# A change to a kernel

A Trainium2 kernel in raw Bass. Each change is traced through the code before it is run; then its result is given, and at the end why.

## The inputs

From the reference program:

~~~python
D_MODEL = 1024
BATCH = 1
SEQ = 512
DEPTH = 2
GRID_W = 64
CTX_LEN = 256
HEAD_DIM = 64
ROPE_THETA = 10000.0
Q_BLOCK = 128
RMS_EPS = 1e-6
H_A = 8
NOPE_A = 64
ROPE_A = 32
V_A = 64
Q_LORA = 384
KV_LORA = 256
H_B = 8
KV_B = 2
G_B = H_B // KV_B
AB_IN = Q_LORA + KV_LORA + ROPE_A + H_B * HEAD_DIM + 2 * KV_B * HEAD_DIM
AB_OUT = H_A * V_A + H_B * HEAD_DIM
H_C = 16
WIN_R = 8
WIN_C = 16
C_WIDTH = H_C * HEAD_DIM
N_GROUPS = 4
EXPERTS_PER_GROUP = 8
N_EXPERTS = N_GROUPS * EXPERTS_PER_GROUP
TOP_K = 2
D_EXPERT = 512
MOE_BLOCK = 128
N_EVEN = (DEPTH + 1) // 2
N_ODD = DEPTH // 2
RET_HEADS = 4
RET_HEAD_DIM = 128
RET_CHUNK = 128
DSA_HEADS = 8
DSA_HEAD_DIM = 64
DSA_PATTERNS = ((128, 1), (512, 4), (2048, 16))
DSA_BLOCK = 128
T5_BUCKETS = 32
T5_MAX_DIST = 2048
MLSTM_HEADS = 4
MLSTM_HEAD_DIM = 256
MLSTM_CHUNK = 128
MLSTM_CONV = 4
D_FF = 2816
FFN_CONV = 3
LN_EPS = 1e-5
DEEPNORM_ALPHA = (2.0 * DEPTH) ** 0.25
DEEPNORM_BETA = (8.0 * DEPTH) ** -0.25
N_ODD_2 = DEPTH // 2
def setup_inputs(seed=0):
    out = dict(first_inputs(seed))
    for name, value in second_inputs(seed + 1).items():
        if name != "x":
            out[name + "_2"] = value
    return out
def setup_inputs(seed=0):
    import zlib
    import numpy as np
    out = dict(_drawn_inputs(seed))
    spreads = {}
    factors = {'norm_mix': 2.919,
     'mla_q_norm': 5.634,
     'mla_kv_norm': 3.095,
     'gqa_q_norm': 6.619,
     'gqa_k_norm': 6.248,
     'na_rpb': 8.0,
     'moe_b_rg': 8.0,
     'moe_b_re': 4.073,
     'rel_bias_2': 6.45,
     'odd_conv_w_2': 5.348,
     'ffn_conv_b_2': 8.0}
    for name, (base, spread) in spreads.items():
        noise = np.random.default_rng([zlib.crc32(name.encode()), seed]).standard_normal(out[name].shape)
        drawn = base * np.exp(spread * noise) if base else spread * noise
        out[name] = __import__('jax').numpy.asarray(drawn.astype(out[name].dtype))
    for name, factor in factors.items():
        out[name] = (out[name] * factor).astype(out[name].dtype)
    return out
~~~

## The kernel

This version passes the check below. Parts that the changes do not touch are left out, as marked.

~~~python
import math
from contextlib import ExitStack
import numpy as np
import concourse.bass as bass
from concourse import mybir
F32 = mybir.dt.float32
F32R = mybir.dt.float32r
I32 = mybir.dt.int32
ACT = mybir.ActivationFunctionType
ALU = mybir.AluOpType
AX = mybir.AxisListType
PART = 128
BANK = 512
D = 1024
DC = D // PART
CTX, SEQ = 256, 512
TOK = CTX + SEQ
CTX_T, SEQ_T, TOK_T = CTX // PART, SEQ // PART, TOK // PART
LAT = slice(CTX, TOK)
DEPTH = 2
GRID_W = 64
ROWS = SEQ // GRID_W
H_A, NOPE_A, ROPE_A, V_A, Q_LORA, KV_LORA = 8, 64, 32, 64, 384, 256
QK_A = NOPE_A + ROPE_A
H_B, KV_B, HEAD = 8, 2, 64
# ... lines 26 to 29 left out
N_GROUPS, PER_GROUP, N_EXPERTS, D_EXPERT = 4, 8, 32, 512
EC = D_EXPERT // PART
SLOTS = 128
RET_H, RET_D = 4, 128
DSA_H = 8
T5_BUCKETS, T5_MAX = 32, 2048
DSA_PATTERNS = ((128, 1), (512, 4), (2048, 16))
ML_H, ML_D, ML_CONV = 4, 256, 4
# ... lines 38 to 120 left out
class NormJob:
    def __init__(self, n, src, dst, gain, bias, sums, size, gated=None):
        self.gated = gated
        self.n, self.src, self.dst, self.gain, self.bias, self.sums, self.inv_n = n, src, dst, gain, bias, sums, 1.0 / size
class Load:
    def __init__(self, slot, source, ring, after):
        self.slot, self.source, self.ring, self.after = slot, source, ring, after
class Ready:
    def __init__(self, ahead):
        self.ahead, self.ring, self.after = ahead, None, None
class Product:
    def __init__(self, operands, shape, take, load, engine, finish):
        self.operands, self.shape, self.take, self.load, self.engine, self.finish = operands, shape, take, load, engine, finish
class Ahead:
    def __init__(self, P, pieces):
        P.ahead_loads += len(pieces)
        self.pieces, self.arrived, self.into = pieces, 16 * P.ahead_loads, P.ahead_in
    def start(self, sp):
        for slot, source in self.pieces:
# ... lines 140 to 148 stand in the diff
    def __call__(self, ins):
        self.n += 1
        ins.then_inc(self.sem, 1)
        self.eng.wait_ge(self.sem, self.n)
def scope(nc, ctx, tag):
    sems = []
    def release():
        for s in sems:
# ... lines 157 to 159 left out
    def sb(name, shape, dt=F32):
        return ctx.enter_context(nc.sbuf_tensor(f"{tag}_{name}", shape, dt))
    def ps(name, shape):
        return ctx.enter_context(nc.psum_tensor(f"{tag}_{name}", shape, F32))
    def sem(name):
        sems.append(nc.alloc_semaphore(f"{tag}_{name}"))
        return sems[-1]
    return sb, ps, sem
def load_stage(nc, A, K, P):
    with ExitStack() as ctx:
        sb, ps, sem = scope(nc, ctx, "load")
        tokens = sb("tokens", [PART, TOK_T, D])
        rows = sb("rows", [PART, len(PARAM_BLOCKS), PART])
        turned = [ps(f"turned{n}", [PART, 4, PART]) for n in range(4)]
        const_in, tokens_in, rows_in = sem("const_in"), sem("tokens_in"), sem("rows_in")
        turned_ready, act_done, dve_done = sem("turned_ready"), sem("act_done"), sem("dve_done")
# ... lines 176 to 180 left out
        def _(sp):
            nonlocal n_const
            for name, tile in (("ident", P.ident), ("ones", P.ones), ("half_ones", P.half_ones)):
                sp.dma_start(tile[:], K[name]).then_inc(const_in, 16)
                n_const += 16
            sp.dma_start(tokens[:, 0:CTX_T, :], A["ctx"][0].rearrange("(t p) d -> p t d", p=PART)).then_inc(tokens_in, 16)
            sp.dma_start(tokens[:, CTX_T:, :], A["x"][0].rearrange("(t p) d -> p t d", p=PART)).then_inc(tokens_in, 16)
# ... lines 188 to 201 left out
        def take(n):
            if n < TOK_T * 2:
                t, half = n // 2, n % 2
                return P.x[:, half * 4:half * 4 + 4, t * PART:(t + 1) * PART], turned[n % 4][:]
            b = n - TOK_T * 2
            return P.cols[:, b * PART:b * PART + used[b]], turned[n % 4][:, 0, 0:used[b]]
        last_param = n_turns - len(PARAM_BLOCKS)
        @block.scalar
        def _(act):
            nonlocal n_rows
            for b, entries in enumerate(PARAM_BLOCKS):
                r = 0
                for name, n in entries:
                    if name.startswith("gqa"):
                        for half in (0, HEAD):
                            act.dma_start(rows[r:r + 1, b, half:half + HEAD], A[name]).then_inc(rows_in, 16)
# ... lines 218 to 222 left out
            for n in range(0, n_turns, 2):
                act.wait_ge(turned_ready, n + 1)
                out, got = take(n)
                nc.scalar.activation(out, got, ACT.Copy).then_inc(act_done, 1)
# ... lines 227 to 263 left out
        sb, ps, sem = scope(nc, ctx, "ada")
# ... lines 265 to 267 left out
        turned = [ps(f"turned{l}", [PART, BANK])[:, 0:12 * DC].rearrange("p (c w) -> p c w", w=2) for l in range(DEPTH)]
        slab_in = [sem(f"slab_in{s}") for s in range(SLOTS_IN)]
        acc_ready, acc_taken, turned_ready, biased, scaled = (
            sem(n) for n in ("acc_ready", "acc_taken", "turned_ready", "biased", "scaled"))
# ... lines 272 to 321 left out
def norm_stage(nc, P, tag, jobs, eps, center=False, ahead=None):
    C = max(len(j.src) for j in jobs)
    with ExitStack() as ctx:
        sb, ps, sem = scope(nc, ctx, tag)
# ... lines 326 to 334 left out
        first = np.cumsum([0] + [len(j.src) for j in jobs]).tolist()
# ... lines 336 to 395 left out
        src=[P.x[:, c, t] for c in range(DC)],
        dst=[P.h[:, c, t] for c in range(DC)],
        gain=[P.scale[:, l, which, c, w:w + 1] for c in range(DC)],
        bias=[P.mod[:, l, 3 * which * DC + c, w:w + 1] for c in range(DC)],
# ... lines 400 to 403 left out
HALF_SLAB = BANK // 2
# ... lines 405 to 407 left out
    def __init__(self, slab, operands, shape, take, engine=None, finish=None):
        self.slab, self.operands, self.shape, self.take, self.engine, self.finish = slab, operands, shape, take, engine, finish
def split_stage(nc, P, tag, x, slabs, products, first, engines=("act", "dve"), banks=8):
    n_x = x.shape[-1]
    with ExitStack() as ctx:
        sb, ps, sem = scope(nc, ctx, tag)
# ... lines 414 to 422 left out
        turn = [engine_of[:n].count(e) for n, e in enumerate(engine_of)]
# ... lines 424 to 499 left out
def product_stage(nc, P, tag, loads, products, engines=("act", "dve"), banks=8, ahead=None):
    with ExitStack() as ctx:
        sb, ps, sem = scope(nc, ctx, tag)
# ... lines 503 to 510 left out
        turn = [engine_of[:n].count(e) for n, e in enumerate(engine_of)]
# ... lines 512 to 557 left out
        if "dve" in engines:
            @block.vector
            def _(dve):
                link = Link(dve, step)
                for n, p in enumerate(products):
                    if engine_of[n] == "dve":
                        dve.wait_ge(ready, n + 1)
                        p.take("dve", result(n), link).then_inc(taken["dve"], 1)
def copy_to(nc, dst, scale=None):
    def take(engine, result, link):
        if engine == "act":
            return nc.scalar.activation(dst, result, ACT.Copy, scale=1.0 if scale is None else scale)
        if scale is None:
            return nc.vector.tensor_copy(dst, result)
        return nc.vector.tensor_scalar(dst, result, scale, None, ALU.mult)
    return take
def activated(nc, dst, func):
    def take(engine, result, link):
        return nc.scalar.activation(dst, result, func)
    return take
def add_scaled(nc, x, gate):
    def take(engine, result, link):
        return nc.vector.scalar_tensor_tensor(x, result, gate, x, ALU.mult, ALU.add)
    return take
def add_deep(nc, x):
    def take(engine, result, link):
        return nc.vector.scalar_tensor_tensor(x, x, ALPHA, result, ALU.mult, ALU.add)
    return take
def load(slot, source, ring=0, after=None):
    return Load(slot, source, ring, after)
def product(operands, shape, take, load=0, engine=None, finish=None):
# ... lines 589 to 593 left out
def rope_stage(nc, P, tag, K, items, spread=None, also=None):
    with ExitStack() as ctx:
        sb, ps, sem = scope(nc, ctx, tag)
# ... lines 597 to 599 left out
        turned = [ps(f"turned{n}", [PART, BANK]) for n in range(2)]
# ... lines 601 to 621 left out
        def _(dve):
            dve.wait_ge(tables_in, 32 * len(kinds))
            for n, (x, p0, rows, kind) in enumerate(items):
# ... lines 625 to 628 left out
                nc.vector.tensor_tensor(by_sin[n % 2][r, :], turned[n % 2][r, :], sin, ALU.mult).then_inc(parts, 1)
                dve.wait_ge(parts, 2 * n + 2)
                nc.vector.tensor_tensor(x, by_cos[n % 2][r, :], by_sin[n % 2][r, :], ALU.add).then_inc(rotated, 1)
        if spread:
            @block.scalar
            def _(act):
                act.wait_ge(rotated, len(items))
                for src, dst in spread:
                    nc.scalar.activation(dst, src, ACT.Copy).then_inc(copied, 1)
class HeadPairs:
    def __init__(self, rows, halves, pairs, sources, keys, out, bias=None):
        self.rows, self.halves, self.pairs, self.sources, self.keys, self.out, self.bias = rows, halves, pairs, sources, keys, out, bias
        self.before = 0
        self.q = None
    def own(self, s):
# ... lines 644 to 664 stand in the diff
        for r, run in enumerate(runs):
# ... lines 666 to 675 stand in the diff
        scores = [ps(f"scores{n}", [PART, 2 * BANK]) for n in range(2)]
        turned = ps("turned", [PART, 2 * BANK])
        mixed = [ps(f"mixed{n}", [PART, BANK]) for n in range(2)]
# ... lines 679 to 691 stand in the diff
                queries, values = run.sources(i, s)
                sp.dma_start(run.q[s][run.own(s), :], queries).then_inc(staged[s], 16)
# ... lines 694 to 700 stand in the diff
                    for s in range(2):
                        stage_head(run, 0, s)
                    if ahead is not None:
                        ahead.start(sp)
                else:
                    stage_pair(run, 0)
                if run.pairs > 1:
                    with sp.Fori(1, run.pairs) as i:
# ... lines 709 to 835 stand in the diff
                            nc.vector.tensor_copy(dst, raw).then_inc(biased_ready, 1)
                        elif len(table.shape) == 3:
                            r = table.shape[1]
                            nc.vector.tensor_tensor(dst.rearrange("p (r c) -> p r c", r=r), raw.rearrange("p (r c) -> p r c", r=r),
# ... lines 840 to 864 stand in the diff
                        nc.vector.memset(run.q[s][run.own(1 - s), :], 0.0).then_inc(cleared, 1)
                    else:
                        dve.sem_inc(cleared, 1)
            find_top(runs[0], 0, 0)
            find_top(runs[0], 0, 1)
            each_turn(dve, runs, body)
def latent_mixer(nc, A, K, P, first, ahead):
    with ExitStack() as ctx:
        sb, _, _ = scope(nc, ctx, "l0")
# ... lines 874 to 880 left out
        with ExitStack() as low:
# ... lines 882 to 885 left out
            with ExitStack() as wide_in:
# ... lines 887 to 891 left out
                heads, at_q = H_B // KV_B, Q_LORA + KV_LORA + ROPE_A
# ... lines 893 to 930 left out
            with ExitStack() as up:
# ... lines 932 to 947 left out
                wv = wkv[:].rearrange("p c (h e) -> p c h e", h=H_A)
                for t in range(TOK_T):
                    products.append(product([(ckv[:, c, t * PART:(t + 1) * PART], wv[:, c, :, NOPE_A:]) for c in range(KVC)],
                                            (0, PART, H_A * V_A), copy_to(nc, va[:, t, :]), 1))
                product_stage(nc, P, "ab_up", loads, products)
            items = [(kr[NOPE_A:QK_A, LAT], NOPE_A, ROPE_A, "a")]
            items += [(qa[:, h, LAT], 0, QK_A, "a") for h in range(H_A)]
            items += [(gq[:, c, LAT], 0, PART, "b") for c in range(H_B // 2)]
# ... lines 956 to 978 stand in the diff
        slot, cols = raw_slab(P, n), slice(n * HALF_SLAB, (n + 1) * HALF_SLAB)
        return [(slot[:, 0:rows_a // PART, :], rows_of(w[0:rows_a, cols]))] + [
            (slot[k * HEAD:(k + 1) * HEAD, rows_a // PART:, :], rows_b[k, :, :, cols]) for k in range(KV_B)]
    return [pieces(n) for n in range(D // HALF_SLAB)]
def out_stage(nc, P, tag, slabs, o, spans, take, first):
    products = []
    for j in range(DC):
        slab, at = divmod(j * PART, HALF_SLAB)
# ... lines 987 to 989 left out
    split_stage(nc, P, tag, o, slabs, products, first, engines=("dve",))
# ... lines 991 to 993 left out
def expert_stage(nc, A, K, P, l, first_tok):
    n_tok = TOK - first_tok
    NT = n_tok // PART
# ... lines 997 to 1000 left out
    with ExitStack() as ctx:
        sb, _, sem = scope(nc, ctx, tag)
# ... lines 1003 to 1015 left out
        def route():
            with ExitStack() as ctx:
# ... lines 1018 to 1023 left out
                turned = [ps(f"turned{n}", [PART, D]) for n in range(2)]
# ... lines 1025 to 1033 left out
                before = sb("before", [PART, NT + 1, N_EXPERTS])
# ... lines 1035 to 1039 left out
                top = sb("top", [PART, 3, NT])
# ... lines 1041 to 1043 left out
                group_mass, gap, share = sb("group_mass", [PART, NT]), sb("gap", [PART, NT]), sb("share", [PART, 3, NT])
                rank, turn, place, block_of, more = (sb(n, [PART, 2, NT]) for n in ("rank", "turn", "place", "block_of", "more"))
# ... lines 1046 to 1052 left out
                consts_in, turned_ready, rows_act = sem("consts_in"), sem("turned_ready"), sem("rows_act")
# ... lines 1054 to 1080 left out
                    def turn(t):
                        at = first_tok + t * PART
                        if t >= 2:
                            pe.wait_ge(rows_act, 2 * t - 2)
                        for c in range(DC):
                            last = nc.tensor.transpose(turned[t % 2][:, c * PART:(c + 1) * PART], P.h[:, c, at:at + PART], P.ident[:])
                        last.then_inc(turned_ready, 1)
# ... lines 1088 to 1229 left out
                turned_ready, feats_act, feats_dve = sem("turned_ready"), sem("feats_act"), sem("feats_dve")
# ... lines 1231 to 1459 left out
                    def mix(t):
                        dve.wait_ge(weighted, t + 1)
                        nc.vector.scalar_tensor_tensor(mixed[t % 2][:], picked[t][1], weight[:, t, 1:2], mixed[t % 2][:],
                                                       ALU.mult, ALU.add).then_inc(mixed_ready, 1)
# ... lines 1464 to 1484 left out
def window_tables(nc, A, K, P, tag, rpb_cols, heads, table):
    H = heads.stop - heads.start
    J = REL_R - 1
    PER = 4
    with ExitStack() as ctx:
        sb, ps, sem = scope(nc, ctx, tag)
# ... lines 1491 to 1518 left out
def neighbourhood_mixer(nc, A, K, P, q, first, ahead):
    with ExitStack() as ctx:
        sb, _, _ = scope(nc, ctx, "na")
# ... lines 1522 to 1524 left out
        for n in range(3 * D // HALF_SLAB):
            part, at = divmod(n, D // HALF_SLAB)
# ... lines 1527 to 1537 left out
        with ExitStack() as low:
# ... lines 1539 to 1541 left out
            turned = [ps(f"turned{odd}", [PART, BANK]) for odd in range(2)]
            raw_in, cleared, turned_ready, taken = sem("raw_in"), sem("cleared"), sem("turned_ready"), sem("taken")
# ... lines 1544 to 1548 left out
            def _(pe):
                pe.wait_ge(raw_in, 16)
                for odd in range(2):
                    for n in range(2):
                        last = nc.tensor.matmul(turned[odd][odd * GRID_W:odd * GRID_W + REL_C, n * ROWS_IN:(n + 1) * ROWS_IN], raw[:, n, :],
                                                P.ident[0:ROWS_IN, 0:ROWS_IN], start=True, stop=True)
                    last.then_inc(turned_ready, 1)
            @block.vector
            def _(dve):
                nc.vector.memset(rpb_cols[:], 0.0).then_inc(cleared, 1)
                dve.wait_ge(cleared, 1)
                for odd in range(2):
                    dve.wait_ge(turned_ready, odd + 1)
# ... lines 1562 to 1568 stand in the diff
                sb, _, _ = scope(nc, low, f"win{part}")
                table = sb("table", [PART, GRID_W, HALF, REL_R - 1])
                window_tables(nc, A, K, P, f"tab{part}", rpb_cols, slice(part * HALF, (part + 1) * HALF), table)
                pair0 = part * HALF // 2
                def source(i, s):
                    return (q[s * HEAD:(s + 1) * HEAD, bass.ds(i + pair0, 1), :],
# ... lines 1575 to 1587 stand in the diff
                            gain=[gain(c) for c in range(DC)], bias=None if bias is None else [bias(c) for c in range(DC)],
                    sums=P.ones, size=D)]
def final_norm(nc, P, ahead):
    at = P.col["norm_final"]
    norm_stage(nc, P, "final", lat_norm_job(P, lambda c: P.cols[:, at + c:at + c + 1], None), 0, ahead=ahead)
def layer_norm(nc, P, l, which, ahead):
    g, b = (P.col[n] + (2 * l + which) * DC for n in ("ln_g_2", "ln_b_2"))
    norm_stage(nc, P, f"ln{l}{which}", lat_norm_job(P, lambda c: P.cols[:, g + c:g + c + 1], lambda c: P.cols[:, b + c:b + c + 1]),
               1, center=True, ahead=ahead)
def retention_stage(nc, K, P, q, k, v, y):
    with ExitStack() as ctx:
        sb, ps, sem = scope(nc, ctx, "ret")
        decay = sb("decay", [PART, RET_H, SEQ])
        weighted = [sb(f"weighted{n}", [PART, SEQ]) for n in range(2)]
        scores = [ps(f"scores{n}", [PART, BANK]) for n in range(2)]
        acc = [ps(f"acc{n}", [PART, BANK]) for n in range(2)]
        decay_in, scores_ready, weighted_ready, acc_ready, taken = (
            sem(n) for n in ("decay_in", "scores_ready", "weighted_ready", "acc_ready", "taken"))
# ... lines 1606 to 1611 left out
        def _(pe):
            def score(n):
# ... lines 1614 to 1616 left out
                nc.tensor.matmul(scores[n % 2][:, b * PART:], k[:, h, b * PART:(b + 1) * PART], q[:, h, b * PART:],
                                 start=True, stop=True).then_inc(scores_ready, 1)
# ... lines 1619 to 1630 left out
        def _(dve):
            dve.wait_ge(decay_in, 16)
            for n in range(N):
                h, b = divmod(n, SEQ_T)
                dve.wait_ge(scores_ready, n + 1)
# ... lines 1636 to 1640 left out
        def _(act):
            for h in range(RET_H):
                act.wait_ge(acc_ready, (h + 1) * SEQ_T)
                nc.scalar.activation(y[:, h, :], acc[h % 2][:], ACT.Copy).then_inc(taken, 1)
def distance_tables(nc, A, K, P, table):
    SPAN = SEQ + PART
    with ExitStack() as ctx:
        sb, ps, sem = scope(nc, ctx, "dist")
        by_bucket, seen = sb("by_bucket", [PART, SPAN]), sb("seen", [PART, SEQ])
        bias, bias_wide = sb("bias", [PART, DSA_H]), sb("bias_wide", [PART, DSA_H, PART])
        rows = [sb(f"rows{n}", [PART, SPAN]) for n in range(2)]
        acc = [ps(f"acc{n}", [PART, 2, BANK]) for n in range(2)]
        ins, widened, acc_ready, rows_ready, added = (sem(n) for n in ("ins", "widened", "acc_ready", "rows_ready", "added"))
# ... lines 1654 to 1658 left out
        def _(sp):
            sp.wait_ge(cleared, 1)
            sp.dma_start(bias[0:T5_BUCKETS, :], A["rel_bias_2"]).then_inc(ins, 16)
            sp.dma_start(by_bucket[:], K["by_bucket"]).then_inc(ins, 16)
            sp.dma_start(seen[:], K["seen"]).then_inc(ins, 16)
# ... lines 1664 to 1681 left out
        def _(dve):
            nc.vector.memset(bias[:], 0.0).then_inc(cleared, 1)
            dve.wait_ge(ins, 48)
            nc.vector.tensor_copy(bias_wide[:], bias[:].unsqueeze(2).to_broadcast([PART, DSA_H, PART])).then_inc(widened, 1)
# ... lines 1686 to 1690 left out
            dve.wait_ge(back, 16 * DSA_H)
            nc.vector.tensor_tensor(table[:], table[:], seen[:].unsqueeze(1).to_broadcast([PART, DSA_H, SEQ]), ALU.add).then_inc(added, 1)
def even_mixer(nc, A, K, P, first, ahead):
    with ExitStack() as ctx:
        sb, _, _ = scope(nc, ctx, "even")
# ... lines 1696 to 1701 left out
        PER = RET_H * RET_D // HALF_SLAB
        for n in range(7 * PER):
            part, at = divmod(n, PER)
# ... lines 1705 to 1712 left out
        with ExitStack() as low:
            sb, _, _ = scope(nc, low, "even_y")
            y = sb("y", [PART, RET_H, SEQ])
            retention_stage(nc, K, P, qk[:, 0:RET_H, :], qk[:, RET_H:, :], v, y)
            jobs = [NormJob(n=SEQ, src=[y[:, h, :]], dst=[y[:, h, :]], gain=[P.ones[:, 0:1]], bias=None, sums=P.ones, size=RET_D,
                            gated=([g[:, h, :]], [P.o[:, h, LAT]])) for h in range(RET_H)]
            norm_stage(nc, P, "head_norm", jobs, 1, center=True)
        with ExitStack() as low:
# ... lines 1721 to 1736 stand in the diff
        return P.cols[:, at:at + 1]
    def take(engine, result, link):
        ins = nc.vector.tensor_scalar(y, result, tap(0), None, ALU.mult)
        for back in range(1, ML_CONV):
            link(ins)
            ins = nc.vector.scalar_tensor_tensor(y[:, back:], result[:, 0:SEQ - back], tap(back), y[:, back:], ALU.mult, ALU.add)
        return ins
    return take
def memory_gates(nc, A, K, P, raw_i, raw_f, key_log, minus_top, floor):
    with ExitStack() as ctx:
        sb, ps, sem = scope(nc, ctx, "gates")
        bias_i, bias_f = sb("bias_i", [ML_H, 1]), sb("bias_f", [ML_H, 1])
        row = sb("row", [ML_H, ML_H, PART])
        log_f, minus, low, tail, run, u, g, f_g = (sb(n, [ML_H, SEQ]) for n in ("log_f", "minus", "low", "tail", "run", "u", "g", "f_g"))
        ones = sb("ones", [ML_H, SEQ])
        spread = [ps(f"spread{n}", [PART, BANK]) for n in range(4)]
        turned = ps("turned", [PART, SEQ_T, ML_H])
        ins, step, tail_ready, tail_done, gates_ready = (sem(n) for n in ("ins", "step", "tail_ready", "tail_done", "gates_ready"))
        turned_ready, spread_ready, taken_top, taken_floor, taken_u = (
            sem(n) for n in ("turned_ready", "spread_ready", "taken_top", "taken_floor", "taken_u"))
        block = ctx.enter_context(nc.Block())
        @block.sync
        def _(sp):
            sp.dma_start(bias_i[:], A["odd_gate_b_2"][0, 0:ML_H].rearrange("(p a) -> p a", a=1)).then_inc(ins, 16)
            sp.dma_start(bias_f[:], A["odd_gate_b_2"][0, ML_H:].rearrange("(p a) -> p a", a=1)).then_inc(ins, 16)
            sp.dma_start(row[:], K["row"]).then_inc(ins, 16)
        @block.vector
        def _(dve):
# ... lines 1765 to 1767 left out
            dve.wait_ge(ins, 48)
# ... lines 1769 to 1779 left out
            dve.wait_ge(turned_ready, 1)
            V.tensor_copy(key_log[:], turned[:]).then_inc(taken_u, 1)
# ... lines 1782 to 1785 left out
        def _(act):
            act.wait_ge(tail_ready, 1)
            nc.scalar.activation(tail[:], tail[:], ACT.Exp).then_inc(tail_done, 1)
            act.wait_ge(tail_done, 1)
            nc.scalar.activation(tail[:], tail[:], ACT.Ln, bias=ones[:, 0:1]).then_inc(tail_done, 1)
            for h in range(ML_H):
                act.wait_ge(spread_ready, 2 * h + 2)
                nc.scalar.activation(floor[:, h, :], spread[(2 * h + 1) % 4][:], ACT.Exp).then_inc(taken_floor, 1)
        @block.tensor
        def _(pe):
            pe.wait_ge(ins, 48)
# ... lines 1797 to 1799 left out
            last.then_inc(turned_ready, 1)
# ... lines 1801 to 1806 left out
def memory_stage(nc, K, P, q, k, v, gate_o, key_log, minus_top, floor, ahead):
    DCH = ML_D // PART
    with ExitStack() as ctx:
        sb, ps, sem = scope(nc, ctx, "mem")
# ... lines 1811 to 1815 left out
        part = [sb(f"part{n}", [PART, SEQ]) for n in range(DCH)]
        scores = [ps(f"scores{n}", [PART, BANK]) for n in range(2)]
        acc = [[ps(f"acc{n}{e}", [PART, BANK]) for e in range(DCH + 1)] for n in range(2)]
        future_in, masked_ready, decay_ready, scores_ready = sem("future_in"), sem("masked_ready"), sem("decay_ready"), sem("scores_ready")
# ... lines 1820 to 1891 left out
        sb, _, _ = scope(nc, ctx, "odd")
# ... lines 1893 to 1931 left out
        sb, _, sem = scope(nc, ctx, tag)
# ... lines 1933 to 2074 left out
        sb, ps, sem = scope(nc, ctx, "store")
        rows = [sb(f"rows{n}", [PART, D]) for n in range(2)]
        turned = [[ps(f"turned{n}{half}", [PART, BANK]) for half in range(2)] for n in range(2)]
        turned_ready, act_done, dve_done = sem("turned_ready"), sem("act_done"), sem("dve_done")
# ... lines 2079 to 2113 left out
    def __init__(self, col):
        self.col = col
# ... lines 2116 to 2122 left out
        sem = ctx.enter_context(nc.semaphore("dbg"))
# ... lines 2124 to 2133 left out
        sb, _, _ = scope(nc, ctx, "all")
        P = Place(col=param_columns())
        P.x = sb("x", [PART, DC, TOK])
        P.h = sb("h", [PART, DC, TOK])
        P.cols = sb("cols", [PART, len(PARAM_BLOCKS) * PART])
        P.cond = sb("cond", [PART, DC, 2])
        P.mod = sb("mod", [PART, DEPTH, 6 * DC, 2])
        P.scale = sb("scale", [PART, DEPTH, 2, DC, 2])
        P.gq_gain = sb("gq_gain", [PART, 1])
        P.eps = sb("eps", [PART, 2])
        P.ident, P.ones, P.half_ones = (sb(n, [PART, PART]) for n in ("ident", "ones", "half_ones"))
        P.ahead = sb("ahead", [PART, DC, BANK])
        P.ahead_in, P.ahead_loads = nc.alloc_semaphore("ahead_in"), 0
        P.zero, P.rows_cleared = sb("zero", [PART, 128]), nc.alloc_semaphore("rows_cleared")
        P.h_dram = nc.dram_tensor("h_rows", [TOK, D], F32, kind="Internal").ap()
        P.t_dram = nc.dram_tensor("t_rows", [DSA_H, PART * (SEQ + PART)], F32, kind="Internal").ap()
        P.y_dram = nc.dram_tensor("y_rows", [BLOCKS_MAX * SLOTS, D], F32, kind="Internal").ap()
        P.pool_sems = [[nc.alloc_semaphore(f"pool{l}_{n}") for n in range(3 + TOK_T)] for l in range(DEPTH)]
# ... lines 2152 to 2156 left out
                def take(j, t):
                    w = int(at + t.start < CTX)
                    return add_scaled(nc, P.x[:, j, at + t.start:at + t.stop], P.mod[:, l, 2 * DC + j, w:w + 1])
# ... lines 2160 to 2208 left out
def kernel(**inputs):
# ... lines 2210 to 2213 left out
    for kind, group, place in (("in", inputs, A), ("const", shape_constants(), K)):
        for name, value in group.items():
            a = np.ascontiguousarray(value)
            arrays[f"{kind}_{name}"] = a
            place[name] = nc.dram_tensor(f"{kind}_{name}", a.shape, mybir.dt.from_np(a.dtype), kind="ExternalInput").ap()
# ... lines 2219 to 2222 left out
~~~

## The check

Each version is built for the chip and then run in the instruction-level simulator with its race detector on. The run must end, and the outputs must be finite and agree with the reference within bounds. A version can fail by a data race, a semaphore race, a deadlock, NaN or inf, wrong values, a read of memory that it has not written, or a refusal by the build. The simulator fills memory that was never written with NaN and refuses most reads of bytes that still belong to an earlier tile. The race detector takes semaphore waits and drains, with what follows from them, as order. Queue order serves between TensorE's matmuls and transposes, except in the row-tile case below; on another engine it does not order a compute instruction's write after an earlier compute instruction's read, whatever the distance. It also counts as data races, when nothing orders them, two engines on one PSUM bank and 32-partition quadrant, reads included; two matmuls from different row tiles of one tiling mode into one bank and quadrant; and two Pool instructions in which different Q7 cores both read or both write the same 16 partitions, the cores being counted from each operand's start partition. A wait on an engine's compute instruction covers its earlier compute instructions. Most reads of SBUF or PSUM bytes last written under another tensor's name are refused, padding included.

## Change 1, to the kernel above

~~~diff
--- before.py
+++ after.py
@@ -140,9 +140,6 @@
             sp.dma_start(slot, source).then_inc(self.into, 16)
     def wait(self, eng):
         eng.wait_ge(self.into, self.arrived)
-class QueryGroup:
-    def __init__(self, tiles, first):
-        self.tiles, self.first = tiles, first
 class Link:
     def __init__(self, eng, sem):
         self.eng, self.sem, self.n = eng, sem, 0
@@ -644,21 +641,26 @@
         return slice(s * HEAD, (s + 1) * HEAD) if self.halves else slice(0, self.rows)
 def each_turn(eng, runs, body):
     for r, run in enumerate(runs):
-        if run.pairs > 1:
-            with eng.Fori(0, run.pairs - 1) as i:
-                body(run, i, run, i + 1)
-        body(run, run.pairs - 1, runs[r + 1] if r + 1 < len(runs) else None, 0)
-def attention_stage(nc, P, tag, runs, groups, n_keys, ahead=None):
-    steps = [(g, t) for g, grp in enumerate(groups) for t in range(len(grp.tiles))]
-    NT, G = len(steps), len(groups)
-    U, V = 2 * NT, 2 * G
-    n_q = sum(len(g.tiles) for g in groups) * PART
+        end = run.pairs - 1
+        before = (runs[r - 1], runs[r - 1].pairs - 1) if r else None
+        behind = (runs[r + 1], 0) if r + 1 < len(runs) else None
+        body((run, 0), before, (run, 1) if end else behind)
+        if end > 1:
+            with eng.Fori(1, end) as i:
+                body((run, i), (run, i - 1), (run, i + 1))
+        if end:
+            body((run, end), (run, end - 1), behind)
+def attention_stage(nc, P, tag, runs, tiles, n_keys, ahead=None):
+    NT = len(tiles)
+    U = 2 * NT
+    n_q = NT * PART
     KC = n_keys // PART
+    RESULT, TURNED = slice(0, HEAD), slice(PART, 2 * PART)
     biased = runs[0].bias is not None
     for r in range(1, len(runs)):
         runs[r].before = runs[r - 1].before + runs[r - 1].pairs
     if biased:
-        per_tile = [len(runs[0].bias(0, u // NT, steps[u % NT][1])) for u in range(U)]
+        per_tile = [len(runs[0].bias(0, u // NT, u % NT)) for u in range(U)]
         bias_steps = [sum(per_tile[:u + 1]) for u in range(U)]
     with ExitStack() as ctx:
         sb, ps, sem = scope(nc, ctx, tag)
@@ -666,10 +668,10 @@
             run.q = [sb(f"q{r}{s}", [run.rows, n_q]) for s in range(2)]
         cleared = sem("cleared")
         v = [sb(f"v{s}", [PART, KC, HEAD]) for s in range(2)]
-        probs = [sb(f"probs{n}", [PART, n_keys]) for n in range(2)]
+        lifted = [sb(f"lifted{n}", [PART, n_keys]) for n in range(2)] if biased else None
         raised = [sb(f"raised{n}", [PART, n_keys]) for n in range(2)]
-        probs_t = [[sb(f"probs_t{s}{g}", [PART, KC if len(grp.tiles) > 2 else CTX_T, len(grp.tiles) * PART])
-                    for g, grp in enumerate(groups)] for s in range(2)]
+        raised_t = [sb(f"raised_t{n}", [PART, KC, PART]) for n in range(2)]
+        heads = [sb(f"heads{t}", [PART, 2 * HEAD]) for t in range(NT)]
         top = sb("top", [PART, 2])
         mass = sb("mass", [PART, 2])
         share = sb("share", [PART, 2])
@@ -679,13 +681,16 @@
         staged = [sem(f"staged{s}") for s in range(2)]
         scores_ready, scores_free, biased_ready = sem("scores_ready"), sem("scores_free"), sem("biased_ready")
         top_ready, exp_ready, share_ready = sem("top_ready"), sem("exp_ready"), sem("share_ready")
-        probs_ready, turned_ready, turned_taken = sem("probs_ready"), sem("turned_ready"), sem("turned_taken")
-        mixed_ready, mixed_taken = sem("mixed_ready"), sem("mixed_taken")
+        turned_ready, turned_taken = sem("turned_ready"), sem("turned_taken")
+        mixed_ready, divided, out_ready, out_taken = sem("mixed_ready"), sem("divided"), sem("out_ready"), sem("out_taken")
         block = ctx.enter_context(nc.Block())
-        def two_on(run, i, after, j, u):
-            if u + 2 < U:
-                return run, i, u + 2
-            return None if after is None else (after, j, u + 2 - U)
+        EXP0 = TURNED0 = MIXED0 = DIVIDED0 = OUT_TAKEN0 = 2
+        OUT_READY0 = NT
+        def tile_of(u, turn, before, behind):
+            of = before if u < 0 else behind if u >= U else turn
+            return None if of is None else (*of, u % U)
+        def number(run, i, u):
+            return (i + run.before) * U + u
         @block.sync
         def _(sp):
             def stage_head(run, i, s):
@@ -694,7 +699,7 @@
                 sp.dma_start(v[s][:], values).then_inc(staged[s], 16)
             def stage_pair(run, i):
                 for s in range(2):
-                    sp.wait_ge(mixed_taken, (i + run.before) * V + (s + 1) * G - V + 2)
+                    sp.wait_ge(mixed_ready, number(run, i, (s + 1) * NT - U) + MIXED0)
                     stage_head(run, i, s)
             for r, run in enumerate(runs):
                 if r == 0:
@@ -709,127 +714,113 @@
                         stage_pair(run, i)
         @block.tensor
         def _(pe):
-            pe.sem_inc(turned_ready, 2)
+            pe.sem_inc(turned_ready, TURNED0)
+            pe.sem_inc(mixed_ready, MIXED0)
+            pe.sem_inc(out_ready, OUT_READY0)
             def score(run, i, u):
-                s, n = u // NT, u % NT
-                g, t = steps[n]
-                query, keys = groups[g].tiles[t]
-                n_turn = i + run.before
-                if n == 0:
-                    pe.wait_ge(staged[s], n_turn * 32 + 32)
-                pe.wait_ge(scores_free, n_turn * U + u + 1)
+                s, t = divmod(u, NT)
+                query, keys = tiles[t]
+                if t == 0:
+                    pe.wait_ge(staged[s], (i + run.before) * 32 + 32)
+                pe.wait_ge(scores_free, number(run, i, u) + 1)
                 for at in range(0, keys, BANK):
                     w = min(BANK, keys - at)
                     last = nc.tensor.matmul(scores[u % 2][:, at:at + w], run.q[s][:, query:query + PART], run.keys(i, s)[..., at:at + w],
                                             start=True, stop=True)
                 last.then_inc(scores_ready, 1)
-            def body(run, i, after, j):
-                n_turn = i + run.before
-                def turn(u):
-                    g, t = steps[u % NT]
-                    keys = groups[g].tiles[t][1]
-                    pe.wait_ge(probs_ready, n_turn * U + u + 3)
-                    pe.wait_ge(turned_taken, n_turn * U + u + 1)
-                    for c in range(keys // PART):
-                        last = nc.tensor.transpose(turned[:, c * PART:(c + 1) * PART], probs[u % 2][:, c * PART:(c + 1) * PART],
-                                                   P.ident[:])
-                    last.then_inc(turned_ready, 1)
-                def mix(m, u):
-                    s, g = m // G, m % G
-                    grp = groups[g]
-                    last_keys = max(keys for _, keys in grp.tiles) // PART
-                    pe.wait_ge(turned_taken, n_turn * U + u + 2)
-                    pe.wait_ge(mixed_taken, n_turn * V + m + 1)
-                    for c in range(last_keys):
-                        f = grp.first(c) * PART
-                        end = len(grp.tiles) * PART
-                        last = nc.tensor.matmul(mixed[m % 2][s * HEAD:(s + 1) * HEAD, f:end], v[s][:, c, :],
-                                                probs_t[s][g][:, c, f:end], start=c == 0, stop=c == last_keys - 1)
-                    last.then_inc(mixed_ready, 1)
-                waiting = None
-                m = 0
+            def turn(run, i, u):
+                n = number(run, i, u)
+                pe.wait_ge(exp_ready, n + 1 + EXP0)
+                pe.wait_ge(turned_taken, n + 1)
+                for c in range(tiles[u % NT][1] // PART):
+                    last = nc.tensor.transpose(turned[:, c * PART:(c + 1) * PART], raised[u % 2][:, c * PART:(c + 1) * PART], P.ident[:])
+                last.then_inc(turned_ready, 1)
+            def mix(run, i, u):
+                n, s = number(run, i, u), u // NT
+                pe.wait_ge(turned_taken, n + 2)
+                pe.wait_ge(divided, n - 1 + DIVIDED0)
+                if u < 2 or u >= NT + 2:
+                    pe.wait_ge(out_taken, (i + run.before) * NT + u - 1 - (NT if u >= 2 else 0) + OUT_TAKEN0)
+                chunks = tiles[u % NT][1] // PART
+                for c in range(chunks):
+                    last = nc.tensor.matmul(mixed[u % 2][:, RESULT], raised_t[u % 2][:, c, :], v[s][:, c, :], start=c == 0, stop=c == chunks - 1)
+                last.then_inc(mixed_ready, 1)
+            def turn_result(run, i, u):
+                if u >= NT:
+                    pe.wait_ge(divided, number(run, i, u) + 1 + DIVIDED0)
+                    nc.tensor.transpose(mixed[u % 2][:, TURNED], heads[u - NT][:], P.ident[:]).then_inc(out_ready, 1)
+            def body(turn_now, before, behind):
                 for u in range(U):
-                    coming = two_on(run, i, after, j, u)
+                    coming, last, older = (tile_of(u + d, turn_now, before, behind) for d in (2, -1, -2))
                     if coming:
                         score(*coming)
-                    turn(u)
-                    if waiting is not None:
-                        mix(m, waiting)
-                        m, waiting = m + 1, None
-                    g, t = steps[u % NT]
-                    if t == len(groups[g].tiles) - 1:
-                        waiting = u
-                mix(m, waiting)
+                    turn(*turn_now, u)
+                    if last:
+                        mix(*last)
+                    if older:
+                        turn_result(*older)
+                if behind is None:
+                    mix(*turn_now, U - 1)
+                    turn_result(*turn_now, U - 2)
+                    turn_result(*turn_now, U - 1)
             pe.wait_ge(cleared, 2 * len(runs))
             score(runs[0], 0, 0)
             score(runs[0], 0, 1)
             each_turn(pe, runs, body)
         @block.scalar
         def _(act):
+            act.sem_inc(exp_ready, EXP0)
             act.sem_inc(turned_taken, 1)
-            act.sem_inc(mixed_taken, 2)
+            act.sem_inc(out_taken, OUT_TAKEN0)
             if not biased:
                 act.sem_inc(scores_free, 2)
             def exponent(run, i, u):
-                g, t = steps[u % NT]
-                keys = groups[g].tiles[t][1]
-                n_tile = (i + run.before) * U + u
-                act.wait_ge(top_ready, n_tile + 1)
+                n, keys = number(run, i, u), tiles[u % NT][1]
+                act.wait_ge(top_ready, n + 1)
+                act.wait_ge(turned_ready, n - 1 + TURNED0)
+                src = lifted[u % 2] if biased else scores[u % 2]
+                nc.scalar.activation(raised[u % 2][:, 0:keys], src[:, 0:keys], ACT.Exp, bias=top[:, u % 2:u % 2 + 1],
+                                     accum_out=mass[:, u % 2:u % 2 + 1]).then_inc(exp_ready, 1)
                 if not biased:
-                    act.wait_ge(probs_ready, n_tile + 1)
-                src = raised[u % 2] if biased else scores[u % 2]
-                ins = nc.scalar.activation(raised[u % 2][:, 0:keys], src[:, 0:keys], ACT.Exp, bias=top[:, u % 2:u % 2 + 1],
-                                           accum_out=mass[:, u % 2:u % 2 + 1])
-                ins.then_inc(exp_ready, 1)
-                if not biased:
-                    act.wait_ge(exp_ready, n_tile + 1)
+                    act.wait_ge(exp_ready, n + 1 + EXP0)
                     act.sem_inc(scores_free, 1)
-            def body(run, i, after, j):
-                n_turn = i + run.before
-                def copy_turned(u):
-                    s, n = u // NT, u % NT
-                    g, t = steps[n]
-                    keys = groups[g].tiles[t][1]
-                    act.wait_ge(turned_ready, n_turn * U + u + 3)
-                    nc.scalar.activation(probs_t[s][g][:, 0:keys // PART, t * PART:(t + 1) * PART],
-                                         turned[:, 0:keys].rearrange("p (c q) -> p c q", q=PART), ACT.Copy).then_inc(turned_taken, 1)
-                def take(m):
-                    s, g = m // G, m % G
-                    act.wait_ge(mixed_ready, n_turn * V + m + 1)
-                    n = len(groups[g].tiles) * PART
-                    nc.scalar.activation(run.out(i, s, groups[g].tiles[0][0], n), mixed[m % 2][s * HEAD:(s + 1) * HEAD, 0:n],
-                                         ACT.Copy).then_inc(mixed_taken, 1)
-                waiting = False
-                m = 0
+            def copy_turned(run, i, u):
+                n, keys = number(run, i, u), tiles[u % NT][1]
+                act.wait_ge(turned_ready, n + 1 + TURNED0)
+                act.wait_ge(mixed_ready, n - 1 + MIXED0)
+                nc.scalar.activation(raised_t[u % 2][:, 0:keys // PART, :], turned[:, 0:keys].rearrange("p (c q) -> p c q", q=PART),
+                                     ACT.Copy).then_inc(turned_taken, 1)
+            def take_result(run, i, u):
+                if u >= NT:
+                    act.wait_ge(out_ready, (i + run.before) * NT + u - NT + 1 + OUT_READY0)
+                    nc.scalar.activation(run.out(i, tiles[u - NT][0]), mixed[u % 2][:, TURNED], ACT.Copy).then_inc(out_taken, 1)
+            def body(turn_now, before, behind):
                 for u in range(U):
-                    coming = two_on(run, i, after, j, u)
+                    coming, older = (tile_of(u + d, turn_now, before, behind) for d in (2, -2))
+                    copy_turned(*turn_now, u)
                     if coming:
                         exponent(*coming)
-                    copy_turned(u)
-                    if waiting:
-                        take(m)
-                        m, waiting = m + 1, False
-                    g, t = steps[u % NT]
-                    waiting = t == len(groups[g].tiles) - 1
-                take(m)
+                    if older:
+                        take_result(*older)
+                if behind is None:
+                    take_result(*turn_now, U - 2)
+                    take_result(*turn_now, U - 1)
             exponent(runs[0], 0, 0)
             exponent(runs[0], 0, 1)
             each_turn(act, runs, body)
         @block.vector
         def _(dve):
+            dve.sem_inc(divided, DIVIDED0)
             if biased:
                 dve.sem_inc(scores_free, 2)
-            dve.sem_inc(probs_ready, 2)
             def find_top(run, i, u):
-                s, n = u // NT, u % NT
-                g, t = steps[n]
-                keys = groups[g].tiles[t][1]
-                n_turn = i + run.before
-                dve.wait_ge(scores_ready, n_turn * U + u + 1)
+                s, t = divmod(u, NT)
+                n, keys = number(run, i, u), tiles[t][1]
+                dve.wait_ge(scores_ready, n + 1)
                 src = scores[u % 2]
                 if biased:
-                    dve.wait_ge(probs_ready, n_turn * U + u + 1)
-                    src = raised[u % 2]
+                    dve.wait_ge(exp_ready, n - 1 + EXP0)
+                    src = lifted[u % 2]
                     for at, w, table in run.bias(i, s, t):
                         dst, raw = src[:, at:at + w], scores[u % 2][:, at:at + w]
                         if table is None:
@@ -840,25 +831,31 @@
                                                     table, ALU.add).then_inc(biased_ready, 1)
                         else:
                             nc.vector.tensor_tensor(dst, raw, table, ALU.add).then_inc(biased_ready, 1)
-                    dve.wait_ge(biased_ready, n_turn * bias_steps[U - 1] + bias_steps[u])
+                    dve.wait_ge(biased_ready, (i + run.before) * bias_steps[U - 1] + bias_steps[u])
                     dve.sem_inc(scores_free, 1)
                 nc.vector.tensor_reduce(top[:, u % 2:u % 2 + 1], src[:, 0:keys], AX.X, ALU.max, negate=True).then_inc(top_ready, 1)
-            def body(run, i, after, j):
-                n_turn = i + run.before
-                def normalise(u):
-                    g, t = steps[u % NT]
-                    keys = groups[g].tiles[t][1]
-                    dve.wait_ge(exp_ready, n_turn * U + u + 1)
-                    nc.vector.reciprocal(share[:, u % 2:u % 2 + 1], mass[:, u % 2:u % 2 + 1]).then_inc(share_ready, 1)
-                    dve.wait_ge(share_ready, n_turn * U + u + 1)
-                    dve.wait_ge(turned_ready, n_turn * U + u + 1)
-                    nc.vector.tensor_scalar(probs[u % 2][:, 0:keys], raised[u % 2][:, 0:keys], share[:, u % 2:u % 2 + 1], None,
-                                            ALU.mult).then_inc(probs_ready, 1)
+            def invert(run, i, u):
+                dve.wait_ge(exp_ready, number(run, i, u) + 1 + EXP0)
+                dve.wait_ge(divided, number(run, i, u) - 1 + DIVIDED0)
+                nc.vector.reciprocal(share[:, u % 2:u % 2 + 1], mass[:, u % 2:u % 2 + 1]).then_inc(share_ready, 1)
+            def divide(run, i, u):
+                n, (s, t) = number(run, i, u), divmod(u, NT)
+                dve.wait_ge(share_ready, n + 1)
+                dve.wait_ge(mixed_ready, n + 1 + MIXED0)
+                if s == 0:
+                    dve.wait_ge(out_ready, (i + run.before) * NT + t + 1 - NT + OUT_READY0)
+                nc.vector.tensor_scalar(heads[t][:, s * HEAD:(s + 1) * HEAD], mixed[u % 2][:, RESULT], share[:, u % 2:u % 2 + 1], None,
+                                        ALU.mult).then_inc(divided, 1)
+            def body(turn_now, before, behind):
                 for u in range(U):
-                    normalise(u)
-                    coming = two_on(run, i, after, j, u)
+                    coming, last = (tile_of(u + d, turn_now, before, behind) for d in (2, -1))
+                    invert(*turn_now, u)
                     if coming:
                         find_top(*coming)
+                    if last:
+                        divide(*last)
+                if behind is None:
+                    divide(*turn_now, U - 1)
             for run in runs:
                 for s in range(2):
                     if run.halves:
@@ -956,23 +953,21 @@
             items += [(gk[:, LAT], 0, PART, "b")]
             spread = [(kr[NOPE_A:QK_A, :], ka[NOPE_A:QK_A, h, :]) for h in range(H_A)]
             rope_stage(nc, P, "rope", K, items, spread, lambda sp: clear_rows(P, sp))
-        def group(q0, tiles, keys):
-            return QueryGroup(tiles=[(q0 + t * PART, keys) for t in range(tiles)], first=lambda c: 0)
-        groups = [group(0, CTX_T, CTX), group(CTX, SEQ_T, TOK)]
+        tiles = [(t * PART, CTX if t < CTX_T else TOK) for t in range(TOK_T)]
         P.o = P.h
         def source_a(i, s):
             h = i * 2 + s
             return qa[:, bass.ds(h, 1), :], va[:, :, bass.ds(h * V_A, V_A)]
-        def out_a(i, s, q0, n):
-            return P.o[s * HEAD:(s + 1) * HEAD, bass.ds(i, 1), q0:q0 + n]
+        def out_a(i, q0):
+            return P.o[:, bass.ds(i, 1), q0:q0 + PART]
         def source_b(i, s):
             return gq[s * HEAD:(s + 1) * HEAD, bass.ds(i, 1), :], gv[:, :, s * HEAD:(s + 1) * HEAD]
-        def out_b(i, s, q0, n):
-            return P.o[s * HEAD:(s + 1) * HEAD, bass.ds(i + H_A // 2, 1), q0:q0 + n]
+        def out_b(i, q0):
+            return P.o[:, bass.ds(i + H_A // 2, 1), q0:q0 + PART]
         attention_stage(nc, P, "attn", [
             HeadPairs(QK_A, False, H_A // 2, source_a, lambda i, s: ka[:, bass.ds(i * 2 + s, 1), :], out_a),
             HeadPairs(PART, True, H_B // 2, source_b, lambda i, s: gk[:], out_b),
-        ], groups, TOK, ahead)
+        ], tiles, TOK, ahead)
 def ab_out_slabs(P, w):
     rows_a, rows_b = H_A * V_A, w[H_A * V_A:].rearrange("(k h e) n -> k e h n", k=KV_B, e=HEAD)
     def pieces(n):
@@ -1562,7 +1557,7 @@
                     rows = slice(odd * GRID_W, odd * GRID_W + REL_C)
                     nc.vector.tensor_copy(rpb_cols[rows], turned[odd][rows, 0:2 * ROWS_IN].rearrange("p (h r) -> p h r", r=REL_R)[:, :, 1 - odd:REL_R - odd]
                                           ).then_inc(taken, 1)
-        groups = [QueryGroup(tiles=[(t * PART, TOK) for t in range(SEQ_T)], first=lambda c: 0)]
+        tiles = [(t * PART, TOK) for t in range(SEQ_T)]
         HALF = H_C // 2
         for part in range(2):
             with ExitStack() as low:
@@ -1575,13 +1570,13 @@
                             v[:, :, bass.ds((i + pair0) * 2 * HEAD + s * HEAD, HEAD)])
                 def keys(i, s):
                     return k[:, bass.ds(i + pair0, 1), :]
-                def out(i, s, q0, n):
-                    return q[s * HEAD:(s + 1) * HEAD, bass.ds(i + pair0, 1), q0:q0 + n]
+                def out(i, q0):
+                    return q[:, bass.ds(i + pair0, 1), q0:q0 + PART]
                 def bias(i, s, t):
                     j0 = REL_R // 2 - 1 - 2 * t
                     rows = table[:, :, bass.ds(i * 2 + s, 1), j0:j0 + ROWS].rearrange("p c a r -> p (a r) c")
                     return [(0, CTX, None), (CTX, SEQ, rows)]
-                attention_stage(nc, P, f"attn_n{part}", [HeadPairs(PART, True, HALF // 2, source, keys, out, bias)], groups, TOK,
+                attention_stage(nc, P, f"attn_n{part}", [HeadPairs(PART, True, HALF // 2, source, keys, out, bias)], tiles, TOK,
                                 ahead if part == 1 else None)
 def lat_norm_job(P, gain, bias):
     return [NormJob(n=SEQ, src=[P.x[:, c, LAT] for c in range(DC)], dst=[P.x[:, c, LAT] for c in range(DC)],
@@ -1721,16 +1716,16 @@
             sb, _, _ = scope(nc, low, "even_d")
             table = sb("table", [PART, DSA_H, SEQ])
             distance_tables(nc, A, K, P, table)
-            groups = [QueryGroup(tiles=[(t * PART, (t + 1) * PART) for t in range(SEQ_T)], first=lambda c: c)]
+            tiles = [(t * PART, (t + 1) * PART) for t in range(SEQ_T)]
             def source(i, s):
                 return qkd[s * HEAD:(s + 1) * HEAD, bass.ds(i, 1), :], vd[:, :, bass.ds(i * 2 * HEAD + s * HEAD, HEAD)]
             def keys(i, s):
                 return qkd[:, bass.ds(i + DSA_H // 2, 1), :]
-            def out(i, s, q0, n):
-                return P.o[s * HEAD:(s + 1) * HEAD, bass.ds(i + RET_H, 1), CTX + q0:CTX + q0 + n]
+            def out(i, q0):
+                return P.o[:, bass.ds(i + RET_H, 1), CTX + q0:CTX + q0 + PART]
             def bias(i, s, t):
                 return [(0, (t + 1) * PART, table[:, bass.ds(i * 2 + s, 1), SEQ - (t + 1) * PART:SEQ])]
-            attention_stage(nc, P, "attn_d", [HeadPairs(PART, True, DSA_H // 2, source, keys, out, bias)], groups, SEQ, ahead)
+            attention_stage(nc, P, "attn_d", [HeadPairs(PART, True, DSA_H // 2, source, keys, out, bias)], tiles, SEQ, ahead)
 def convolved(nc, P, c, n_chunks, y):
     def tap(back):
         at = P.col["odd_conv_w_2"] + (ML_CONV - 1 - back) * n_chunks + c
~~~

### Trace

1. The diff in order.
- `QueryGroup` goes.
- `each_turn` passes (run, i) pairs for the present, previous and next turn; the Fori now runs from 1 to `end`.
- `attention_stage` takes `tiles`; U = 2·NT.
- Buffers: `probs` and `probs_t` go. `lifted` (biased only), `raised_t[2]` and `heads[NT]` come.
- Semaphores: `probs_ready` and `mixed_taken` go. `divided`, `out_ready` and `out_taken` come, and starting values are named.
- SP: `stage_pair` waits on `mixed_ready`.
- PE: `turn` transposes `raised`. `mix` yields [queries, 64] in `mixed[u%2]` columns 0–63. `turn_result` transposes `heads` into columns 128–255 of the same bank.
- ACT: `exponent`, `copy_turned`, `take_result`.
- DVE: `invert` and `divide` replace `normalise`.
- The three callers pass `tiles` and an `out(i, q0)` of 128 partitions.

2. Counts. With n = T·U + u, the starting value 2 makes `exp_ready`, `turned_ready`, `mixed_ready` and `divided` read k+3 once tile k is done. `turned_taken` starts at 1 and reads k+2; `share_ready`, `top_ready` and `scores_ready` read k+1. So `n + 1 + EXP0` means tile n and `n - 1 + EXP0` means tile n−2. For n=0 and 1 the latter asks 1 and 2, which the starting values meet. Each of these semaphores is incremented by one engine only, so no wait can be met by a competing engine.

3. `raised` and `mass`. Does exp(u) overwrite what a reader still needs? `act.wait_ge(turned_ready, n - 1 + TURNED0)` is n+1, transpose n−2 done, so `raised[u%2]` is free. `mass[u%2]` is read by `invert(u-2)`, and exp has no direct wait on that. DVE issues `invert(u-2)` and then `find_top(u)`, and exp(u) waits `top_ready` n+1; a wait on a DVE instruction covers its earlier ones. Closed by that wait.

4. `top`, `lifted`, `scores`. In the biased case `find_top(u)` waits `exp_ready` n+1, that is exp(n−2) done, before it writes `lifted[u%2]` and `top`. The earlier `tensor_reduce` read of `lifted` is behind exp(n−2) through `top_ready`. Without bias, score(u) waits `scores_free` n+1, which ACT raises only after its own wait for exp(n−2), and `find_top` waits that score. The bias pieces cover 0:768 in the window and 0:(t+1)·128 in the causal case, which equals the columns reduced and exponentiated, so no unwritten `lifted` column is read.

5. `turned` and `raised_t`. turn(u) waits `turned_taken` n+1, copy n−1; with 768 keys it fills columns 0–767 of two banks. copy(u) waits `turned_ready` n+3 and `mixed_ready` n+1, mix n−2, before writing `raised_t[u%2]`. mix(u) waits `turned_taken` n+2, copy n. Each line closes its own hazard.

6. `mixed`, the shared bank. The Trainium skill's PSUM page states that two engines on one bank and quadrant collide even at disjoint columns, so columns 0–63 and 128–255 give no protection. Take NT=4, U=8, T=1.
- mix(u=0), n=8: `divided` 9 means tile 6, the last user of bank 0. `out_taken` asks 4+0−1+2=5. Tile 6 of turn 0 has result index 2, whose copy brings the count to 2+3=5. Closed.
- u=1: asks 6, index 3 gives 6.
- u=2 to 5: tile u−2 is below NT and had no `turn_result`, so only `divided` matters.
- u=6: asks 4+6−1−4+2=7; tile 4 is index 4, giving 2+5=7.
- u=7: asks 8; tile 5 gives 8.
- T=0, u=0 and 1: asks 1 and 2, met by the start.

7. Within the same bank: `turn_result(u)` waits `divided` n+3, so DVE has left the bank; PE issues it in iteration u+2 before mix(u+2), and ACT reads it after `out_ready`. mix opens with `start=c == 0` and runs its group uninterrupted, so the transpose cannot clear bits of an open group. U is even, so parity holds across turns.

8. `heads` and `share`. `divide` at s=0 waits `out_ready` T·NT+t+1; after turn T−1's tile t the count is NT+(T−1)·NT+t+1, equal. For T=0 it is t+1≤NT. At s=1 the transpose waits the s=1 division, which follows s=0 on DVE, so both halves are written before the first read. `invert` waits `divided` n+1, tile n−2, before rewriting `share[u%2]`; `divide` waits `share_ready` n+1.

9. Staging. `number(run, i, (s + 1) * NT - U) + MIXED0` for T=1, NT=4: s=0 gives 8+4−8+2=6, mix of tile 3; s=1 gives 10, mix of tile 7. These are the last reads of `v[0]` and `v[1]`; the scores came earlier on PE. Could this stall? mix(7) of turn 0 is issued in iteration 0 of turn 1, and the first head-1 score is needed at iteration 2. mix(3) comes in iteration 4, the first head-0 score of the next turn in iteration 6. Neither blocks.

10. Queue cycles. PE iteration u: score(u+2), turn(u), mix(u−1), turn_result(u−2). ACT: copy(u), exp(u+2), take(u−2). DVE: invert(u), find_top(u+2), divide(u−1).
- mix(u−1) needs take(u−3), in ACT iteration u−1 behind exp(u+1), which needs score(u+1) and turn(u−1), both PE iteration u−1.
- That find_top(u+1) sits behind divide(u−3), fed by mix(u−3) of PE iteration u−2.
- turn_result(u−2) needs divide(u−2), DVE iteration u−1, fed by mix(u−2).
- copy(u) needs turn(u) and mix(u−2), both earlier or present.
All edges point to earlier or already issued work.

11. Turn edges. For pairs=4, `end`=3: body 0, Fori 1–2, body 3. `i - 1` is at least 0 and `i + 1` at most 3. Run 1 starts with `before` = (run 0, 3), which finishes run 0's last results with run 0's `out`. The tail mixes U−1, divides it, and turns and takes U−2 and U−1, only when `behind is None`. Nothing is dropped.

12. Layout and callers. `heads` is [query, s·64+d]; its transpose is [s·64+d, query], the rows the old `out` wrote. `mix` contracts keys, with `raised_t` stationary and `v` moving. Tile key counts match the old groups, the causal one included. In the window mixer `out` overwrites both halves of `q` for pair i. Is the staging DMA of head 1 finished? The first take there is for u=NT, whose score waited `staged[1]`; head 0's wait came before. Closed. The next pair's DMA reads another chunk.

13. Legality and space. PE writes PSUM only, DVE reads one PSUM tensor, ACT copies 128×128 fp32. PSUM stays 4+2+2=8 banks. In the window call `probs_t` at 24 KiB goes; `raised_t` 6 KiB and `heads` 2 KiB come.

14. No fault was found. The riskiest access is mix into the bank that ACT may still be reading at columns 128–255; `pe.wait_ge(out_taken, ...)` under `if u < 2 or u >= NT + 2` closes it with exact counts. Next is exp's write of `mass`, closed through `top_ready`. The forecast is a pass, with a small remainder for callers in unprinted lines.

Verdict before the run: it passes the check (chance of passing: 88 in 100).

### Result

The version passed the check.

## Why change 1 passed

A near version failed with a data race:

~~~text
RaceCondition: Single-core race (core 0)
WRITE(attn_share) without proper synchronization with prior op READ(attn_share) which is DVE instruction #154, but this WRITE is only synchronized with DVE instructions through #151.
Prior Instruction I-4249 : DVE TensorScalarPtr wait:S[attn_out_ready]>=1 out=[dt.float32@attn_heads0_set:[[128, 128], [1, 64]]] in=[dt.float32@attn_mixed0_set:[[512, 128], [1, 64]], dt.float32@attn_share_set:[[2, 128], [1, 1]]] op0=AluOpType.mult reverse0=False op1=AluOpType.bypass reverse1=False apply_transpose=False is_tensor_scalar_addr=False is_scalar_tensor_tensor=False is_tensor_tensor_scan=False negate_second_output=False  update:S[attn_divided]++1
[cut]
~~~

From that version to this one:

~~~diff
--- before.py
+++ after.py
@@ -837,4 +837,5 @@
             def invert(run, i, u):
                 dve.wait_ge(exp_ready, number(run, i, u) + 1 + EXP0)
+                dve.wait_ge(divided, number(run, i, u) - 1 + DIVIDED0)
                 nc.vector.reciprocal(share[:, u % 2:u % 2 + 1], mass[:, u % 2:u % 2 + 1]).then_inc(share_ready, 1)
             def divide(run, i, u):
~~~

The easiest break is the reuse of `share[u%2]`. `invert(u)` rewrites the column that `divide(u-2)` reads as its scalar, both on DVE. The deciding rule is in the check's text: on any engine but TensorE, queue order does not order a compute instruction's write after an earlier compute instruction's read.

The near version's `invert` had only its `exp_ready` wait. The message names a read of `attn_share` by an instruction that writes `attn_heads0` and waits `attn_out_ready` >= 1. By the code that is `divide` for turn 0, u=0; the unnamed writer is likely `invert` for u=2.

`invert(2)` waits for exp(2), which waits `top_ready` 3 from `find_top(2)`. The queue runs `invert(0)`, `find_top(2)`, `invert(1)`, `find_top(3)`, `divide(0)`. If `divide(0)` is #154, `find_top(2)` is likely #151, exactly the limit reported.

The added `dve.wait_ge(divided, number(run, i, u) - 1 + DIVIDED0)` asks 2-1+2 = 3 there, the value that `divide(0)` leaves after the start of 2. It cannot stall: `divide(u-2)` is issued one iteration earlier.

The Trainium skill warns that VectorE's drain does not secure a same-engine read after write; it gives no measurement for this write after read. The near version on a chip: not run.

The trace in hindsight. Step 8 decided it: it has `invert` wait `divided` n+1, tile n−2, "before rewriting `share[u%2]`", and the near version failed without that line. Recounted: n=2 asks 3, and `divide(0)` raises 2 to 3. Step 14 ranked the `mixed` bank and `mass` as riskiest; their waits do hold (mix at T=1, u=0 asks 5, met by result index 2), and no run shows either without them. The pass settles, for the simulator, the unprinted caller lines that step 14 left open. No step rested on a guess.

To carry over. When a per-tile scalar gains a later reader on the same VectorE queue, check that its next write waits, directly or through another engine's wait, on that reader's own semaphore or on that of a later VectorE compute instruction, or comes behind an explicit drain, since a wait on the producer's chain may reach only instructions issued before the read.
